# A change to a kernel

A Trainium2 kernel in raw Bass. Each change is traced through the code before it is run; then its result is given, and at the end why.

## The inputs

From the reference program:

~~~python
D_MODEL = 1024
BATCH = 1
SEQ = 512
DEPTH = 1
DEC_BATCH = 8
DEC_SEQ = 1
PAST_LEN = 4096
PAGE_SIZE = 128
D_RNN = D_MODEL
RG_BLOCKS = 16
RG_BW = D_RNN // RG_BLOCKS
CONV_W = 4
RG_C = 8.0
GLA_HEADS = 4
GLA_DK = D_MODEL // 2
GLA_DV = D_MODEL
GLA_DKH = GLA_DK // GLA_HEADS
GLA_DVH = GLA_DV // GLA_HEADS
GLA_RANK = 16
GLA_TAU = 16.0
GLA_CHUNK = 64
N_GROUPS = 4
EXP_PER_GROUP = 8
N_EXPERTS = N_GROUPS * EXP_PER_GROUP
D_EXPERT = 512
TOP_K = 2
MOE_BLOCK = 128
ALPHA = (2.0 * DEPTH) ** 0.25
BETA = (8.0 * DEPTH) ** -0.25
LN_EPS = 1e-5
RMS_EPS = 1e-6
N_IN = 2 * D_RNN + 2 * GLA_DK + 2 * GLA_DV + GLA_RANK + 2 * D_MODEL
kernel_name = 'hawk_gla_hiermoe_deepnorm_adaln_step'
F32 = jnp.float32
~~~

The reference program's inputs, by name, type and shape:

~~~text
x_prompt: float32 [1, 512, 1024]
x_sample: float32 [8, 1, 1024]
state_conv: float32 [1, 8, 3, 1024]
state_rglru: float32 [1, 8, 1024]
state_gla: float32 [1, 8, 4, 128, 256]
c_prompt: float32 [1, 1024]
c_sample: float32 [8, 1024]
w_mod: float32 [1, 1024, 6144]
b_mod: float32 [1, 6144]
w_in: float32 [1, 1024, 7184]
b_in: float32 [1, 7184]
conv_w: float32 [1, 4, 1024]
conv_b: float32 [1, 1024]
rg_wa: float32 [1, 16, 64, 64]
rg_ba: float32 [1, 1024]
rg_wx: float32 [1, 16, 64, 64]
rg_bx: float32 [1, 1024]
rg_lambda: float32 [1, 1024]
gla_wa2: float32 [1, 16, 512]
gla_ba: float32 [1, 512]
gla_norm_g: float32 [1, 256]
p_a: float32 [1, 1024, 1024]
p_b: float32 [1, 1024, 1024]
w_o: float32 [1, 1024, 1024]
ln1_g: float32 [1, 1024]
ln1_b: float32 [1, 1024]
w_grp: float32 [1, 1024, 4]
b_grp: float32 [1, 4]
w_exp: float32 [1, 1024, 32]
b_exp: float32 [1, 32]
we_gate: float32 [1, 32, 1024, 512]
we_up: float32 [1, 32, 1024, 512]
we_down: float32 [1, 32, 512, 1024]
ln2_g: float32 [1, 1024]
ln2_b: float32 [1, 1024]
~~~

## The kernel

This version passes the check below. Parts that the changes do not touch are left out, as marked.

~~~python
from contextlib import ExitStack
import concourse.bass as bass
from concourse import mybir
F32 = mybir.dt.float32
I32 = mybir.dt.int32
ACT = mybir.ActivationFunctionType
ALU = mybir.AluOpType
AX = mybir.AxisListType.X
P = 128
D = 1024
KD = D // P
T = 512
NS = 8
NT = T + NS
HALF = NT // 2
TILES = 5
ORDER = (4, 0, 1, 2, 3)
LAST_ORDER = (0, 1, 2, 3, 4)
# ... lines 19 to 22 left out
CH = 64
NCH = T // CH
RANK = 16
TAU = 16.0
NG = 4
EPG = 8
# ... lines 29 to 43 left out
LN_EPS = 1e-5
RMS_EPS = 1e-6
# ... lines 46 to 51 stand in the diff
R_CONVW = 41
R_CONVB = 45
# ... lines 54 to 56 left out
R_BIN = 49
R_MISC = 56
ROWS = 57
EARLY_MOD = 4
LATE_MOD = {("rx", 1): 4, ("rx", 3): 5, ("ry", 1): 6, ("ry", 3): 7, ("rx", 5): 8, ("rx", 7): 9, ("ry", 5): 10, ("ry", 7): 11}
def plan_jobs():
    jobs = [("pack", 0)] + [("xt", i) for i in range(TILES)] + [("modT", 0)]
# ... lines 64 to 72 left out
    jobs += [("qk", c) for c in range(8)] + [("al", 0)] + [("la", c) for c in range(HEADS)]
    for g in range(2):
        jobs += [("vs", g), ("v", 2 * g), ("v", 2 * g + 1)]
    jobs += [("kt", i) for i in range(4)]
    for n in range(NCH):
        jobs += [("ds", n), ("gg", n), ("os", n)]
    for c in range(4):
# ... lines 80 to 88 stand in the diff
            jobs.append(("lg", ORDER[p - 2]))
        jobs.append(("wo", ORDER[p]))
        if p >= 1:
            jobs.append(("ht", ORDER[p - 1]))
    jobs += [("lg", ORDER[3]), ("ht", ORDER[4]), ("lg", ORDER[4]), ("rk", 0), ("table", 0), ("plan", 0)]
    return jobs
# ... lines 95 to 102 stand in the diff
def ring_slot(t):
    if t == len(WTILES) - 1:
        return 2
    return (t + 1) % 2
def ring_plan():
    last, turns, plan = {}, {}, []
    for t in range(len(WTILES)):
# ... lines 110 to 114 left out
RING = ring_plan()
def build(nc, t, outs):
# ... lines 117 to 121 left out
    with ExitStack() as ctx:
        def sem(name):
            return ctx.enter_context(nc.semaphore(name))
        MEM = 53100
        mem = ctx.enter_context(nc.sbuf_tensor("mem", [P, MEM], F32))
        ps = ctx.enter_context(nc.psum_tensor("ps", [P, 8, 512], F32))
        def area(at, *shape):
            n = 1
            for s in shape:
                n *= s
            v = mem[:, at:at + n]
            if len(shape) == 2:
                v = v.rearrange("p (a b) -> p a b", b=shape[1])
            if len(shape) == 3:
                v = v.rearrange("p (a b c) -> p a b c", b=shape[1], c=shape[2])
            return v
        ring = [area(s * WT, KD, 512) for s in range(9)]
        B = 3 * WT
        hT = area(B, KD, NT)
        O = area(B + 4160, KD, NT)
        TB = B + 8320
# ... lines 143 to 147 left out
        G = area(6 * WT, KD, NT)
        A0 = 6 * WT + 6144
        A = area(A0, KD, NT)
        Q = area(A0 + 4160, KD, NT)
# ... lines 152 to 154 left out
        Z = area(Z0, KD, NT)
# ... lines 156 to 163 left out
        S = [area(Z0, HEADS, DVH), area(Z0 + 1040, HEADS, DVH)]
# ... lines 165 to 186 left out
        x_tok = area(X0, TILES, D)
# ... lines 188 to 201 left out
        def keep(*shape):
            n = 1
            for s in shape:
                n *= s
            v = area(small[0], *shape)
            small[0] += n
            assert small[0] <= MEM, small[0]
            return v
# ... lines 210 to 214 left out
        fp = keep(KD, ROWS)
# ... lines 216 to 228 left out
        mv = keep(4)
        wpair = keep(TILES, 2)
        fmv = keep(TILES, 4)
        xmv = fmv
        wa2 = area(2 * WT + 2048, 512)
        al = area(2 * WT + 2560, NT)
        scan_mask = area(2 * WT + 3080, NT)
# ... lines 236 to 241 stand in the diff
            for s in shape:
                n *= s
            v = area(rt[0], *shape)
            rt[0] += n
            assert rt[0] <= TB + 2944, rt[0] - TB
# ... lines 247 to 259 left out
        before = rtmp(TILES + 1, NE)
# ... lines 261 to 265 left out
        row = rtmp(3)
# ... lines 267 to 288 left out
        outrow = [area(TB + 2944, D), v_samp]
        job_done = sem("job_done")
        slot_free = [sem(f"slot_free{s}") for s in range(3)]
        w_in_slot = [sem(f"w_in_slot{s}") for s in range(3)]
# ... lines 293 to 299 stand in the diff
        mod_w_in = sem("mod_w_in")
        mod_ready = sem("mod_ready")
# ... lines 302 to 305 left out
        act_step = sem("act_step")
        dve_step = sem("dve_step")
# ... lines 308 to 323 left out
        ya_ready = sem("ya_ready")
# ... lines 325 to 341 left out
        o_done = sem("o_done")
        o_copied = sem("o_copied")
# ... lines 344 to 348 left out
        st_out = [sem(f"st_out{j}") for j in range(2)]
# ... lines 350 to 355 left out
        mod_back = sem("mod_back")
        g2_in = sem("g2_in")
# ... lines 358 to 363 stand in the diff
        lnp_in = sem("lnp_in")
        hf_ready = sem("hf_ready")
# ... lines 366 to 386 left out
        tr_done = pair("tr_done")
        acT_ready = pair("acT_ready")
# ... lines 389 to 398 stand in the diff
        sum_read = sem("sum_read")
        fin_q = sem("fin_q")
# ... lines 401 to 405 left out
        def rows(i):
            return P if i < 4 else NS
        def slot_banks(job):
            s = 2 * (INDEX[job] % 3)
            return ps[:, s:s + 2, :]
        def two_halves(job):
            return slot_banks(job)[:, :, 0:HALF]
        def halves(v):
            return v.rearrange("p (h n) -> p h n", h=2)
        def await_job(eng, job):
# ... lines 416 to 427 stand in the diff
                name, col = WTILES[n]
                s, before, _ = RING[n]
                if before is not None:
                    sp.wait_ge(w_used, before + 1)
                sp.dma_start(ring[s], t[name][0][:, col:col + 512].rearrange("(k p) n -> p k n", p=P))\
                  .then_inc(w_in_slot[s], 16)
            def load_late_mod(m):
                if m > EARLY_MOD:
                    sp.wait_ge(job_done, INDEX[("mod", m - 1)] + 1)
# ... lines 437 to 442 left out
            sp.dma_start(alpha_w[:], t["w_in"][0][:, 5120:5136].rearrange("(k p) n -> p k n", p=P)).then_inc(small_in, 16)
# ... lines 444 to 456 left out
            sp.wait_ge(job_done, INDEX[("pack", 0)] + 1)
            sp.dma_start(bias_v, t["b_in"][0:1, 3 * D:4 * D].to_broadcast([P, D])).then_inc(bias_in, 16)
            def load_state(b):
                if b >= 2:
                    sp.wait_ge(st_out[b % 2], 16 * (b // 2))
                    sp.wait_ge(job_done, INDEX[("os", b - 2)] + 1)
                else:
                    sp.wait_ge(job_done, INDEX[("kt", 3)] + 1)
# ... lines 465 to 470 left out
            sp.dma_start(vs_dram, v_samp[0:NS, :]).then_inc(vs_out, 16)
# ... lines 472 to 479 left out
            for b in range(NS):
                sp.wait_ge(st_ready, b + 1)
                if b + 1 < NS:
                    load_v(b + 1)
                sp.dma_start(new_gla_s[0, b].rearrange("h k v -> k h v"), st[b % 2]).then_inc(st_out[b % 2], 16)
                if b + 2 < NS:
                    load_state(b + 2)
                if b == 4:
# ... lines 488 to 507 stand in the diff
                if m < 2:
                    sp.dma_start(to, w.rearrange("o (p k) n -> p (o k) n", p=P)).then_inc(we_in[3 * slot + m], 16)
                else:
                    sp.dma_start(to.rearrange("p (h a) n -> p h (a n)", h=2),
                                 w.rearrange("o (h p c) n -> p (o h) (c n)", h=2, c=2)).then_inc(we_in[3 * slot + m], 16)
            def store_hf(p):
# ... lines 514 to 520 stand in the diff
            sp.wait_ge(outs_ready, 1)
            sp.dma_start(new_conv_p[0, 0], outrow[0][0:3, :]).then_inc(out_sem, 16)
# ... lines 523 to 528 left out
            sp.wait_ge(job_done, INDEX[("wo", ORDER[4])] + 1)
# ... lines 530 to 535 left out
            sp.wait_ge(job_done, INDEX[("lg", ORDER[4])] + 1)
# ... lines 537 to 545 left out
            with sp.Fori(1, NE // SLOTS + 1) as i:
                for j in range(SLOTS):
                    with sp.If(n > i * SLOTS + j):
                        e = sp.value_load(plan[0:1, bass.ds(i * SLOTS + (j + LD_EXPERT), 1)], min_val=0, max_val=NE - 1)
                        after = sp.value_load(plan[0:1, bass.ds(i * SLOTS + (j + LD_AFTER), 1)], min_val=0, max_val=NBLK)
# ... lines 551 to 557 stand in the diff
                sp.wait_ge(we_in[s], 16)
# ... lines 559 to 569 stand in the diff
                dst = y_prompt[0][i * P:i * P + r, :] if i < 4 else y_sample.rearrange("b o d -> (b o) d")
                sp.dma_start(dst, ft[i][0:r, :]).then_inc(out_sem, 16)
            sp.wait_ge(out_sem, 16 * (4 + TILES))
            sp.wait_ge(s_out, 16)
            for j in range(2):
                sp.wait_ge(st_out[j], 16 * (NS // 2))
        @block.gpsimd
        def _(pool):
            steps = [0]
            def link(ins):
                steps[0] += 1
                ins.then_inc(pool_step, 1)
                pool.wait_ge(pool_step, steps[0])
# ... lines 583 to 608 left out
            link(pool.memset(scan_mask[:, T:NT], 0.0))
            pool.sem_inc(consts, 1)
# ... lines 611 to 617 stand in the diff
            link(pool.iota(ii[:, 0:NE], pattern=[[1, NE]], base=-99, channel_multiplier=0))
            link(pool.tensor_copy(j32[:], ii[:, 0:NE]))
# ... lines 620 to 646 left out
                link(pool.memset(xg[j], 0.0))
            pool.wait_ge(idx_ready, 1)
# ... lines 649 to 655 stand in the diff
            for j in range(2):
                pool.tensor_copy(gidx[j], idx[:, j, 0:1]).then_inc(gidx_copied, 1)
# ... lines 658 to 661 left out
            pool.dma_start(g2s[0:NS, :], mod_dram[0:NS, 5 * D:6 * D]).then_inc(g2_in, 16)
# ... lines 663 to 668 left out
            def scatter(i, j):
                pool.wait_ge(moved[j], i * 16 + 16)
# ... lines 671 to 677 stand in the diff
                    yb[j], None, bounds_check=QT * PAIRS - 1, oob_is_err=False).then_inc(moved[j], 16)
            def two_blocks(i):
# ... lines 680 to 697 left out
        def _(sc):
            steps = [0]
            def link(ins):
                steps[0] += 1
                ins.then_inc(act_step, 1)
                sc.wait_ge(act_step, steps[0])
# ... lines 704 to 711 left out
            for r, m, src in packs:
                sc.dma_start(packrows[r:r + m, :], src).then_inc(pack_in, 16)
            for c0, m, src in ((0, 512, t["gla_ba"]), (512, 256, t["gla_norm_g"]), (768, RANK, b_in[:, 5120:5136])):
                sc.dma_start(packrows[R_MISC:R_MISC + 1, c0:c0 + m], src).then_inc(pack_in, 16)
# ... lines 716 to 721 left out
            await_job(sc, ("pack", 0))
            link(sc.activation(fp[:], slot_banks(("pack", 0))[:, 0, :].rearrange("p (k r) -> p k r", r=64)[:, :, 0:ROWS],
                               ACT.Copy))
            sc.sem_inc(slot_free[0], 1)
            sc.activation(cs[:], fp[:, :, R_C:R_C + 9], ACT.Silu).then_inc(cs_ready, 1)
            def copy_mod(m):
                await_job(sc, ("mod", m))
# ... lines 729 to 736 left out
                sc.sem_inc(freed(("mod", m)), 1)
            for i in range(TILES):
                if i == 0:
                    root_x(1, 2, 5)
                await_job(sc, ("xt", i))
                v = slot_banks(("xt", i)).rearrange("p h (k n) -> p (h k) n", k=4)[:, :, 0:rows(i)]
                sc.activation(hT[:, :, i * P:i * P + rows(i)], v, ACT.Copy).then_inc(freed(("xt", i)), 1)
            sc.wait_ge(early_done, 1)
            for g in range(2):
                sc.activation(mod_sb[0:9, g * 512:(g + 1) * 512], ps[32 * g:32 * g + 9, 6, :], ACT.Copy).then_inc(mod_ready, 1)
            sc.wait_ge(modT_ready, 1)
            sc.wait_ge(slot_free[INDEX[("xt", 4)] % 3], INDEX[("xt", 4)] // 3 + 1)
# ... lines 749 to 753 left out
            sc.activation(lam[:, 3, :], lam[:, 2, :], ACT.Ln, bias=1.0).then_inc(lam_a, 1)
# ... lines 755 to 757 left out
            for g in range(2):
                for c in range(4 * g, 4 * g + 4):
                    await_job(sc, ("rx", c))
                    link(sc.activation(halves(A[:, c, :]), two_halves(("rx", c)), ACT.Identity,
                                       bias=fp[:, c, R_BIN:R_BIN + 1]))
                    sc.sem_inc(freed(("rx", c)), 1)
# ... lines 764 to 768 left out
                for c in range(4 * g, 4 * g + 4):
                    await_job(sc, ("ry", c))
                    link(sc.activation(halves(O[:, c, :]), two_halves(("ry", c)), ACT.Gelu_apprx_tanh,
                                       bias=fp[:, c, R_BIN + 1:R_BIN + 2]))
                    sc.sem_inc(freed(("ry", c)), 1)
# ... lines 774 to 778 left out
                    if c >= 2:
                        sc.wait_ge(ya_ready, c - 1)
                    for name, job, row in (("r", "ra", R_BA), ("i", "ri", R_BX)):
                        await_job(sc, (job, c))
                        link(sc.activation(halves(rg[name][c % 2]), two_halves((job, c)), ACT.Sigmoid,
                                           bias=fp[:, c, row:row + 1]))
                        sc.sem_inc(freed((job, c)), 1)
# ... lines 786 to 790 left out
            for c in range(8):
                await_job(sc, ("qk", c))
                sc.activation(halves(Q[:, c, :]), two_halves(("qk", c)), ACT.Identity,
                              bias=fp[:, c, R_BIN + 2:R_BIN + 3]).then_inc(freed(("qk", c)), 1)
            await_job(sc, ("al", 0))
            link(sc.activation(halves(al[0:RANK, :]), two_halves(("al", 0))[0:RANK], ACT.Identity,
                               bias=fp[0:RANK, 6, R_MISC:R_MISC + 1]))
            sc.sem_inc(freed(("al", 0)), 1)
            sc.sem_inc(al_ready, 1)
            sc.wait_ge(ya_ready, KD)
            for c in range(HEADS):
                await_job(sc, ("la", c))
                sc.activation(halves(L[:, c, :]), two_halves(("la", c)), ACT.Identity,
                              bias=fp[:, c, R_MISC:R_MISC + 1]).then_inc(freed(("la", c)), 1)
            sc.wait_ge(nabs_ready, 1)
            link(sc.activation(EX[:], EX[:], ACT.Exp))
            sc.activation(EX[:], EX[:], ACT.Ln, bias=1.0).then_inc(log_ready, 1)
# ... lines 808 to 812 left out
            for i in range(4):
                await_job(sc, ("kt", i))
                ins = sc.activation(kout_tok[:, i, :], slot_banks(("kt", i))[:, 0, :], ACT.Copy)
                ins.then_inc(freed(("kt", i)), 1)
            sc.sem_inc(kt_ready, 1)
            def gate(c):
                await_job(sc, ("gg", c))
                sc.activation(halves(G[:, c, :]), two_halves(("gg", c)), ACT.Silu, bias=fp[:, c, R_BIN + 4:R_BIN + 5])\
                  .then_inc(freed(("gg", c)), 1)
            sc.wait_ge(mod_out, 16)
            for n in range(NCH):
                gate(n)
                sc.wait_ge(o_done, n + 1)
# ... lines 826 to 828 left out
                sc.activation(o_tok[:, n, :], ps[:, 7, :], ACT.Copy).then_inc(o_copied, 1)
            sc.wait_ge(os_added, NCH)
# ... lines 831 to 840 left out
            def merge_gate(job, c):
                dst, row = (Z, 5) if job == "ga" else (Q, 6)
                await_job(sc, (job, c))
                link(sc.activation(halves(dst[:, c, :]), two_halves((job, c)), ACT.Sigmoid,
                                   bias=fp[:, c, R_BIN + row:R_BIN + row + 1]))
                sc.sem_inc(freed((job, c)), 1)
                sc.sem_inc(sig_ready, 1)
            sc.wait_ge(o_copied, NCH)
# ... lines 849 to 851 left out
            merge_gate("ga", 0)
            normalise_two(1)
            merge_gate("ga", 1)
            normalise_two(2)
# ... lines 856 to 871 stand in the diff
                if g < 3:
                    ins.then_inc(mix_ready, 1)
# ... lines 874 to 876 left out
            sc.sem_inc(freed(("wo", 4)), 1)
            for p, i in enumerate(ORDER):
                for k in range(2):
                    sc.wait_ge(rstd_q, 2 + 2 * p + k + 1)
                    sc.activation(mv[0:rows(i), 2:3], mv[0:rows(i), 1:2], ACT.Sqrt).then_inc(rstd_a, 1)
                await_job(sc, ("ht", i))
                if p >= 2:
                    await_job(sc, ("lg", ORDER[p - 2]))
                v = slot_banks(("ht", i)).rearrange("p h (k n) -> p (h k) n", k=4)[:, :, 0:rows(i)]
                link(sc.activation(hfT[p % 2][:, :, 0:rows(i)], v, ACT.Copy))
                sc.sem_inc(freed(("ht", i)), 1)
# ... lines 888 to 901 left out
            def two_blocks(i):
                for j in range(2):
                    with sc.If(n > i * 2 + j):
                        sc.wait_ge(gu_done, i * 2 + (j + 3))
                        sc.wait_ge(act_ready[j], i + 1)
                        sc.activation(sg[j][64:128, :], ps[0:64, 2 + j, 0:QD], ACT.Silu).then_inc(sg_ready[j], 1)
# ... lines 908 to 912 left out
                        sc.activation(acT[j].rearrange("p c h s -> p (c h s)"), ps[:, 6 + j, 0:P], ACT.Copy)\
                          .then_inc(acT_ready[j], 1)
            with sc.Fori(0, NBLK // 2 // RUN) as run:
# ... lines 916 to 922 stand in the diff
                    for k in range(2):
                        sc.activation(share[p][k][0:r, 0:r], ident[0:r, 0:r], ACT.Copy, scale=wpair[0:r, i, k:k + 1])\
                          .then_inc(share_ready, 1)
            for p, i in enumerate(LAST_ORDER):
                r = rows(i)
# ... lines 928 to 930 left out
        def _(v):
            steps = [0]
            def link(ins):
                steps[0] += 1
                ins.then_inc(dve_step, 1)
                v.wait_ge(dve_step, steps[0])
# ... lines 937 to 943 left out
            def layer_rstd(r, answer):
                roots[0] += 1
                v.wait_ge(answer, roots[0])
# ... lines 947 to 953 stand in the diff
                link(v.tensor_scalar_add(xmv[0:r, i, 1:2], xmv[0:r, i, 1:2], LN_EPS))
            def x_normal(i):
                r = rows(i)
                if i >= 2:
                    await_job(v, ("xt", i - 2))
                link(v.tensor_scalar(xn[i % 2][0:r, :], x_tok[0:r, i, :], xmv[0:r, i, 0:1], xmv[0:r, i, 3:4],
# ... lines 960 to 978 left out
            for g in range(2, 4):
                v.tensor_copy(mod_sb[0:9, g * 512:(g + 1) * 512], ps[32 * g:32 * g + 9, 6, :]).then_inc(mod_ready, 1)
            await_job(v, ("modT", 0))
# ... lines 982 to 984 left out
            v.sem_inc(freed(("modT", 0)), 1)
            v.sem_inc(modT_ready, 1)
            v.wait_ge(slot_free[INDEX[("xt", 4)] % 3], INDEX[("xt", 4)] // 3 + 1)
# ... lines 988 to 1000 left out
            def conv(c):
                v.wait_ge(rx_ready, c + 1)
                if c >= 2:
                    await_job(v, ("ri", c - 2))
# ... lines 1005 to 1014 left out
            def recur(c):
# ... lines 1016 to 1030 left out
                v.sem_inc(ya_ready, 1)
# ... lines 1032 to 1036 left out
            v.wait_ge(freed(("la", 3)), INDEX[("la", 3)] // 3 + 1)
            v.wait_ge(freed(("la", 2)), INDEX[("la", 2)] // 3 + 1)
            v.wait_ge(freed(("la", 1)), INDEX[("la", 1)] // 3 + 1)
# ... lines 1040 to 1055 left out
            def take_v(j):
                await_job(v, ("v", j))
# ... lines 1058 to 1060 left out
                v.sem_inc(freed(("v", j)), 1)
                v.sem_inc(v_ready, 1)
            def take_v_samples(g):
                await_job(v, ("vs", g))
# ... lines 1065 to 1068 left out
                v.sem_inc(freed(("vs", g)), 1)
# ... lines 1070 to 1087 left out
            def add_samples(n):
                await_job(v, ("os", n))
                link(v.tensor_tensor(o_samp, o_samp, slot_banks(("os", n))[:, 0, 0:DVH], ALU.add))
                v.sem_inc(freed(("os", n)), 1)
                v.sem_inc(os_added, 1)
            for n in range(NCH):
                q = 64 * (n % 2)
                v.wait_ge(at_done, n + 1)
                if n >= 2:
                    v.wait_ge(o_done, n - 1)
# ... lines 1098 to 1106 left out
                await_job(v, ("ds", n))
                if n >= 1:
                    v.wait_ge(o_done, n)
# ... lines 1110 to 1117 left out
                v.sem_inc(freed(("ds", n)), 1)
# ... lines 1119 to 1134 left out
            def gate_outputs(m):
                await_job(v, ("ot", m))
                for d in range(2):
                    if m < 4:
                        o = slot_banks(("ot", m))[:, d, :].rearrange("p (h i) -> p h i", h=HEADS)
                        g = G[:, d:KD:2, P * m:P * m + P]
                    else:
                        o = slot_banks(("ot", m))[:, d, 0:P].rearrange("p (h i) -> p h i", h=HEADS)[:, :, 0:NS]
                        g = G[:, d:KD:2, T:NT]
                    link(v.scalar_tensor_tensor(g, o, fp[:, 4 + d, R_MISC:R_MISC + 1], g, ALU.mult, ALU.mult))
# ... lines 1145 to 1166 stand in the diff
            def modvec(k, i):
                if k == 3:
                    return g2b if i < 4 else g2s[0:NS, :]
                return bc[:, k, :] if i < 4 else mod_s[0:NS, k, :]
            def add_route_bias(i):
                r = rows(i)
                await_job(v, ("lg", i))
# ... lines 1174 to 1176 left out
                v.sem_inc(freed(("lg", i)), 1)
            v.wait_ge(lnp_in, 32)
            for p, i in enumerate(ORDER):
# ... lines 1180 to 1186 left out
                else:
                    await_job(v, ("wo", i))
                    link(v.tensor_tensor(uh, slot_banks(("wo", i))[0:r], modvec(0, i).rearrange("p (h n) -> p h n", h=2),
                                         ALU.mult))
                    v.sem_inc(freed(("wo", i)), 1)
# ... lines 1192 to 1201 left out
                if p >= 2:
                    v.wait_ge(hf_out[p % 2], 16 * (p // 2))
                    await_job(v, ("ht", ORDER[p - 2]))
# ... lines 1205 to 1231 left out
            for i in range(TILES):
                gb = g_eq[:, i, :].unsqueeze(2).to_broadcast([P, NG, EPG])
# ... lines 1234 to 1251 left out
            await_job(v, ("rk", 0))
# ... lines 1253 to 1296 left out
            await_job(v, ("table", 0))
# ... lines 1298 to 1303 left out
            await_job(v, ("plan", 0))
# ... lines 1305 to 1312 left out
            def take_result(i, j):
                v.wait_ge(dn_done, i * 2 + (j + 3))
                v.wait_ge(moved[j], i * 16 + 16)
                v.tensor_copy(yb[j], ps[:, 4 + j, 0:QD]).then_inc(y_ready[j], 1)
# ... lines 1317 to 1334 left out
            for k in range(2):
                v.tensor_scalar_mul(share[0][k], ident, wpair[:, LAST_ORDER[0], k:k + 1]).then_inc(first_share, 1)
# ... lines 1337 to 1363 left out
        def _(pe):
            def start(job):
                n = INDEX[job]
                if n >= 3:
                    pe.wait_ge(slot_free[n % 3], n // 3)
                return slot_banks(job)
            def done(ins):
                ins.then_inc(job_done, 1)
            tiles = [0]
            def weight_tile():
                s, _, turn = RING[tiles[0]]
                tiles[0] += 1
                pe.wait_ge(w_in_slot[s], 16 * turn)
                return ring[s]
            def tile_used():
                pe.sem_inc(w_used, 1)
# ... lines 1380 to 1386 left out
            def project(job, w, col, m, src):
                out = start(job)
                for h in range(2):
                    ins = project_half(out, h, w, col, m, src)
                done(ins)
# ... lines 1392 to 1446 left out
            def last_of_tile(job):
                pe.wait_ge(job_done, INDEX[job] + 1)
                tile_used()
# ... lines 1450 to 1515 left out
            for n in range(NCH):
                q, tile = 64 * (n % 2), n // 2
                cols = slice(n * CH, (n + 1) * CH)
# ... lines 1519 to 1532 left out
                gate = start(("gg", n))
                project_half(gate, 0, w, (n % 4) * P, P, hT)
                pe.wait_ge(attm_ready, n + 1)
                if n >= 1:
                    pe.wait_ge(s_ready, n)
                    pe.wait_ge(o_copied, n)
# ... lines 1539 to 1548 left out
                ins.then_inc(o_done, 1)
# ... lines 1550 to 1560 left out
            def turn_outputs(m):
                pe.wait_ge(on_ready, min(8 * m + 8, 8 * 4) // 2 + (1 if m == 4 else 0))
                out = start(("ot", m))
                for d in range(2):
                    if m == 4:
                        ins = pe.transpose(out[:, d, 0:P], o_samp[:, d * P:d * P + P], ident[:])
                        continue
                    to = out[:, d, :].rearrange("p (h n i) -> p h n i", h=HEADS, n=2)
                    for n in range(2):
                        for h in range(2):
# ... lines 1571 to 1591 stand in the diff
                    ins = pe.transpose(out[0:m, k // 4, (k % 4) * P:(k % 4 + 1) * P], src[:, k, :], ident[:])
                done(ins)
            def turn_hf(p):
                i = ORDER[p]
                r = rows(i)
# ... lines 1597 to 1602 left out
            def logits(p):
                i = ORDER[p]
                r = rows(i)
                pe.wait_ge(hfT_ready, p + 1)
                out = start(("lg", i))
                for k in range(KD):
# ... lines 1609 to 1615 stand in the diff
                out = start(("wo", i))
                if i == 4:
                    for k in range(KD):
                        for g in range(4):
                            ins = pe.matmul(out[32 * g:32 * g + NS, 0, 0:256], Z[:, k, T:NT],
# ... lines 1621 to 1651 left out
            for k in range(3):
                ins = pe.matmul(out[0:1, 0, k * NBLK:(k + 1) * NBLK], plan_f[:, k:k + 1], ident[:, 0:NBLK],
# ... lines 1654 to 1660 stand in the diff
            def gate_up(j, slot):
                for k in range(KD):
                    for q in range(QT):
                        w = ring[UNITS[slot][q // 2]]
                        ins = pe.matmul(ps[CAP * q:CAP * q + CAP, 2 + j, 0:QD], xT[j][:, k, :],
# ... lines 1666 to 1684 left out
            def finish(i, j):
# ... lines 1686 to 1689 left out
                for slot in range(SLOTS):
                    with pe.If(lies == slot):
                        pe.wait_ge(we_in[3 * slot + 2], key // SLOT_KEYS * 16)
                        down(j, slot)
            def start_block(i, j):
# ... lines 1695 to 1698 left out
                for slot in range(SLOTS):
                    with pe.If(lies == slot):
                        for m in range(2):
                            pe.wait_ge(we_in[3 * slot + m], key // SLOT_KEYS * 16)
                        gate_up(j, slot)
                pe.wait_ge(xg_in[1 - j], i * 16 + 16 * (1 + j))
                pe.wait_ge(xT_ready[1 - j], i + (1 + j))
                transpose_rows(1 - j)
# ... lines 1707 to 1713 stand in the diff
                                       ident[0:64, 0:64])
                ins.then_inc(tr_done[j], 1)
# ... lines 1716 to 1735 left out
            with pe.If(last[0] > last[1]):
                finish(last[0] - 1, 0)
# ... lines 1738 to 1744 stand in the diff
                    for k in range(2):
                        ins = pe.matmul(ps[0:r, 2 * (p % 4) + h, :], share[p][k][0:r, 0:r], yp[i][0:r, k, 512 * h:512 * h + 512],
                                        start=(k == 0), stop=(k == 1))
                    ins.then_inc(sum_done, 1)
_INS = ["x_prompt", "x_sample", "state_conv", "state_rglru", "state_gla", "c_prompt", "c_sample", "w_mod", "b_mod",
        "w_in", "b_in", "conv_w", "conv_b", "rg_wa", "rg_ba", "rg_wx", "rg_bx", "rg_lambda", "gla_wa2", "gla_ba",
# ... lines 1751 to 1768 left out
~~~

## The check

Each version is built for the chip and then run in the instruction-level simulator with its race detector on. The run must end, and the outputs must be finite and agree with the reference within bounds. A version can fail by a data race, a semaphore race, a deadlock, NaN or inf, wrong values, a read of memory that it has not written, or a refusal by the build. The simulator fills memory that was never written with NaN and refuses most reads of bytes that still belong to an earlier tile.

## Change 1, to the kernel above

~~~diff
--- before.py
+++ after.py
@@ -46,6 +46,11 @@
 BIG = 1e30
 MAX = 3.4e38
 WT = KD * 512
+MERGE = (("ga", 1), ("gb", 0), ("gb", 1), ("pa", 0), ("pa", 1), ("pb", 0), ("pb", 1))
+PRODUCTS = 7
+ONE, SIX, FIVE, SEVEN, TWO, THREE, FOUR = range(1, PRODUCTS + 1)
+AFTER_PA = PRODUCTS * 5
+AFTER_PB = PRODUCTS * 7
 R_C = 0
 R_CONVST = 9
 R_H0 = 33
@@ -80,9 +85,7 @@
         jobs.append(("ga", c))
         if c:
             jobs.append(("ot", c - 1))
-    jobs += [("pa", 0), ("ot", 3), ("pa", 1), ("ot", 4), ("pa", 2), ("pa", 3)]
-    for a, b, g in (("ga", "pa", 1), ("gb", "pb", 0), ("gb", "pb", 1)):
-        jobs += [(a, c) for c in range(4 * g, 4 * g + 4)] + [(b, c) for c in range(4 * g, 4 * g + 4)]
+    jobs += [("ot", 3), ("ot", 4)]
     jobs += [("rlT", 0), ("hlT", 0)]
     for p in range(TILES):
         if p >= 2:
@@ -95,8 +98,8 @@
 JOBS = plan_jobs()
 INDEX = {job: n for n, job in enumerate(JOBS)}
 WTILES = ([("w_in", c) for c in (0, 1024, 512, 1536, 2048, 2560, 3072, 3584, 4096, 4608)]
-          + [("w_in", 5136), ("p_a", 0), ("w_in", 5136 + 512), ("p_a", 512)]
-          + [("w_in", 6160), ("p_b", 0), ("w_in", 6160 + 512), ("p_b", 512)]
+          + [("w_in", 5136), ("w_in", 5136 + 512), ("w_in", 6160), ("w_in", 6160 + 512)]
+          + [("p_a", 0), ("p_a", 512), ("p_b", 0), ("p_b", 512)]
           + [("w_o", 0), ("w_o", 512)])
 MOD_TILES = 0
 EARLY = 512 * EARLY_MOD
@@ -236,6 +239,11 @@
         v_samp = keep(D)
         g2s = v_samp
         q_base = keep(1)
+        lhs_sum = [area(B + 4160 + 1024 * j, 4, 256) for j in range(4)]
+        rhs_sum = [area(TB + 1040 * j, 4, HALF) for j in range(3)] + [keep(4, HALF)]
+        u2 = keep(2, HALF)
+        c22 = area(TB + 3120, 2, HALF)
+        part = v_samp[:, 0:2 * HALF].rearrange("p (j n) -> p j n", j=2)
         rt = [TB]
         def rtmp(*shape):
             n = 1
@@ -293,7 +301,7 @@
         w_used = sem("w_used")
         rows_clear = sem("rows_clear")
         pack_in = sem("pack_in")
-        x_in = [sem(f"x_in{i}") for i in range(TILES)]
+        rows_in = [sem(f"rows_in{i}") for i in range(TILES)]
         early_in = [sem(f"early_in{k}") for k in range(KD)]
         early_done = sem("early_done")
         bmod_in = sem("bmod_in")
@@ -358,6 +366,12 @@
         yb_ready = sem("yb_ready")
         sig_ready = sem("sig_ready")
         z_ready = sem("z_ready")
+        product_done = sem("product_done")
+        sums_ready = sem("sums_ready")
+        p1_copied = sem("p1_copied")
+        p_taken = sem("p_taken")
+        c11_taken = sem("c11_taken")
+        c_taken = sem("c_taken")
         s_out = sem("s_out")
         mix_ready = sem("mix_ready")
         outs_ready = sem("outs_ready")
@@ -389,10 +403,7 @@
         dn_done = sem("dn_done")
         y_ready = pair("y_ready")
         started = sem("started")
-        pe_turns = sem("pe_turns")
-        pool_turns = sem("pool_turns")
-        sp_turns = sem("sp_turns")
-        yp_in = [sem(f"yp_in{i}") for i in range(TILES)]
+        turned = sem("turned")
         first_share = sem("first_share")
         share_ready = sem("share_ready")
         sum_done = sem("sum_done")
@@ -416,12 +427,18 @@
             eng.wait_ge(job_done, INDEX[job] + 1)
         def freed(job):
             return slot_free[INDEX[job] % 3]
+        def product_bank(b):
+            return ps[:, 2 * b:2 * b + 2, 0:HALF]
+        def merged(s):
+            name, g = MERGE[s]
+            return (Z if name in ("ga", "pa") else Q), 4 * g
+        EARLY_T, LATE_T = slice(0, HALF), slice(HALF, NT)
         block = ctx.enter_context(nc.Block())
         @block.sync
         def _(sp):
             for i in range(4):
-                sp.dma_start(x_tok[:, i, :], t["x_prompt"][0, i * P:(i + 1) * P, :]).then_inc(x_in[i], 16)
-            sp.dma_start(x_tok[0:NS, 4, :], t["x_sample"].rearrange("b o d -> (b o) d")).then_inc(x_in[4], 16)
+                sp.dma_start(x_tok[:, i, :], t["x_prompt"][0, i * P:(i + 1) * P, :]).then_inc(rows_in[i], 16)
+            sp.dma_start(x_tok[0:NS, 4, :], t["x_sample"].rearrange("b o d -> (b o) d")).then_inc(rows_in[4], 16)
             for k in range(KD):
                 sp.dma_start(early_w[k], t["w_mod"][0, k * P:(k + 1) * P, 0:EARLY]).then_inc(early_in[k], 16)
             def load_tile(n):
@@ -488,20 +505,18 @@
                     load_tile(MOD_TILES + 10)
             sp.wait_ge(s_ready, NCH)
             sp.dma_start(new_gla_p[0, 0].rearrange("h k v -> k h v"), S[NCH % 2]).then_inc(s_out, 16)
-            load_tile(MOD_TILES + 11)
-            load_tile(MOD_TILES + 12)
-            load_tile(MOD_TILES + 13)
-            load_tile(MOD_TILES + 14)
-            sp.wait_ge(job_done, INDEX[("pa", 7)] + 1)
+            for n in range(11, 17):
+                load_tile(n)
+            sp.wait_ge(o_done, NCH)
+            load_tile(len(WTILES) - 1)
+            load_tile(17)
+            sp.wait_ge(product_done, AFTER_PA)
             sp.dma_start(bc.rearrange("p v d -> p (v d)"), mod_dram[8:9, 2 * D:5 * D].to_broadcast([P, 3 * D]))\
               .then_inc(mod_back, 16)
             sp.wait_ge(yb_ready, 2 * TILES)
             for v, name in enumerate(("ln1_g", "ln1_b")):
                 sp.dma_start(lnp[:, v, :], t[name][0:1, :].to_broadcast([P, D])).then_inc(lnp_in, 16)
-            sp.wait_ge(o_done, NCH)
-            load_tile(len(WTILES) - 1)
-            for n in range(MOD_TILES + 15, len(WTILES) - 1):
-                load_tile(n)
+            load_tile(18)
             def load_expert(slot, m, e):
                 w = t[("we_gate", "we_up", "we_down")[m]][0, bass.ds(e, 1) if not isinstance(e, int) else slice(e, e + 1)]
                 to = ring[UNITS[slot][m]]
@@ -514,7 +529,7 @@
                 i = ORDER[p]
                 sp.wait_ge(hf_ready, p + 1)
                 sp.dma_start(hf_dram[i * P:i * P + rows(i), :], hf[p % 2][0:rows(i), :]).then_inc(hf_out[p % 2], 16)
-            sp.wait_ge(job_done, INDEX[("pb", 7)] + 1)
+            sp.wait_ge(product_done, AFTER_PB)
             sp.dma_start(mod_s[0:NS].rearrange("p v d -> p (v d)"), mod_dram[0:NS, 2 * D:5 * D]).then_inc(mod_back, 16)
             for m in range(3):
                 load_expert(0, m, 0)
@@ -551,7 +566,7 @@
                         for m in range(3):
                             if m != 1:
                                 sp.wait_ge(gu_done if m == 0 else dn_done, after + 2)
-                                sp.sem_inc(sp_turns, 1)
+                                sp.sem_inc(turned, 1)
                             sp.wait_ge(we_in[3 * j + m], i * 16)
                             load_expert(j, m, e)
             for s in range(3 * SLOTS):
@@ -559,11 +574,11 @@
             for j, at in ((0, N_EVEN), (1, N_ODD)):
                 m = sp.value_load(plan[0:1, at:at + 1], min_val=0, max_val=NBLK // 2)
                 sp.wait_ge(moved[j], m * 16 + 16)
-                sp.sem_inc(sp_turns, 1)
+                sp.sem_inc(turned, 1)
             for i in LAST_ORDER:
                 r = rows(i)
                 sp.dma_start(yp[i][0:r], pair_dram[2 * P * i:2 * P * i + 2 * r, :].rearrange("(p k) d -> p k d", k=2))\
-                  .then_inc(yp_in[i], 16)
+                  .then_inc(rows_in[i], 16)
             for p, i in enumerate(LAST_ORDER):
                 sp.wait_ge(y_out_ready, p + 1)
                 r = rows(i)
@@ -611,7 +626,7 @@
             pool.wait_ge(mod_out, 16)
             link(pool.memset(area(GE, 1128 + DVH), 0.0))
             pool.sem_inc(qz_clear, 1)
-            pool.wait_ge(yb_ready, 2 * TILES)
+            pool.wait_ge(z_ready, 2)
             ii = iota_i.bitcast(I32)
             link(pool.iota(ii[:, 0:NG], pattern=[[1, NG]], base=-99, channel_multiplier=0))
             link(pool.tensor_copy(j4[:], ii[:, 0:NG]))
@@ -649,7 +664,7 @@
             for j in range(2):
                 pool.wait_ge(hf_out[j], 16 * (3 - j))
             def gather(j):
-                pool.sem_inc(pool_turns, 1)
+                pool.sem_inc(turned, 1)
                 pool.indirect_dma_start(xg[j], None, hf_dram.rearrange("t (q d) -> (t q) d", q=QT),
                                         bass.IndirectOffsetOnAxis(ap=gidx[j][:, 0:1], axis=0),
                                         bounds_check=QT * NT - 1, oob_is_err=False).then_inc(xg_in[j], 16)
@@ -671,7 +686,7 @@
                 pool.tensor_copy(sidx[j], column(i * 2 + j, 1)).then_inc(sidx_copied, 1)
                 pool.wait_ge(sidx_copied, i * 2 + (j + 1))
                 pool.wait_ge(y_ready[j], i + 2)
-                pool.sem_inc(pool_turns, 1)
+                pool.sem_inc(turned, 1)
                 pool.indirect_dma_start(
                     pair_dram.rearrange("t (q d) -> (t q) d", q=QT),
                     bass.IndirectOffsetOnAxis(ap=sidx[j][:, 0:1], axis=0),
@@ -856,16 +871,35 @@
             merge_gate("ga", 2)
             normalise_two(3)
             normalise_rows(o_samp, 2 * NCH).then_inc(on_ready, 1)
-            for c in range(3, 8):
-                merge_gate("ga", c)
-            for c in range(8):
-                merge_gate("gb", c)
+            merge_gate("ga", 3)
+            for s in range(len(MERGE)):
+                sc.wait_ge(product_done, PRODUCTS * s + ONE)
+                if s:
+                    sc.wait_ge(c_taken, 2 * s)
+                sc.activation(u2, product_bank(0), ACT.Copy).then_inc(p1_copied, 1)
+                if MERGE[s][0] not in ("ga", "gb"):
+                    continue
+                dst, c0 = merged(s)
+                row = R_BIN + (5 if MERGE[s][0] == "ga" else 6)
+                bias = [fp[:, c, row:row + 1] for c in range(c0, c0 + 4)]
+                sc.wait_ge(product_done, PRODUCTS * s + TWO)
+                for j in range(2):
+                    ins = sc.activation(dst[:, c0 + j, EARLY_T], product_bank(0)[:, j, :], ACT.Sigmoid, bias=bias[j])
+                ins.then_inc(c11_taken, 1)
+                sc.wait_ge(c_taken, 2 * s + 1)
+                for j in range(2):
+                    sc.activation(dst[:, c0 + j, LATE_T], dst[:, c0 + j, LATE_T], ACT.Sigmoid, bias=bias[j])
+                sc.wait_ge(c_taken, 2 * s + 2)
+                for j in range(2, 4):
+                    ins = sc.activation(dst[:, c0 + j, :], dst[:, c0 + j, :], ACT.Sigmoid, bias=bias[j])
+                link(ins)
+                sc.sem_inc(sig_ready, 4)
             for k, (job, m) in enumerate((("rlT", 11), ("hlT", 9))):
                 await_job(sc, (job, 0))
                 link(sc.activation(outrow[k][0:m, :].rearrange("p (h n) -> p h n", h=2), slot_banks((job, 0))[0:m], ACT.Copy))
                 sc.sem_inc(freed((job, 0)), 1)
                 sc.sem_inc(outs_ready, 1)
-            sc.wait_ge(z_ready, KD)
+            sc.wait_ge(z_ready, 2)
             await_job(sc, ("wo", 4))
             for g in range(4):
                 ins = sc.activation(lt[0:NS, g * 256:(g + 1) * 256], slot_banks(("wo", 4))[32 * g:32 * g + NS, 0, 0:256], ACT.Copy)
@@ -916,7 +950,7 @@
                 with sc.If(n > run * (2 * RUN)):
                     with sc.Fori(0, RUN) as step:
                         two_blocks(run * RUN + step)
-            sc.wait_ge(yp_in[LAST_ORDER[0]], 16)
+            sc.wait_ge(rows_in[LAST_ORDER[0]], 32)
             for p, i in enumerate(LAST_ORDER):
                 r = rows(i)
                 if p:
@@ -947,7 +981,7 @@
                 link(v.reciprocal(mv[0:r, 3:4], mv[0:r, 2:3]))
             def x_stats(i):
                 r = rows(i)
-                v.wait_ge(x_in[i], 16)
+                v.wait_ge(rows_in[i], 16)
                 for h in range(2):
                     link(v.bn_stats(stats[0:r, h, :], x_tok[0:r, i, 512 * h:512 * h + 512]))
                 link(v.bn_aggr(xmv[0:r, i, 0:2], stats[0:r].rearrange("p a b -> p (a b)")))
@@ -1145,22 +1179,103 @@
                     v.sem_inc(yb_ready, 1)
                 v.sem_inc(freed(("ot", m)), 1)
             v.wait_ge(freed(("gg", 7)), INDEX[("gg", 7)] // 3 + 1)
+            SOURCE = {"ga": hT, "gb": hT, "pa": A, "pb": G}
+            def lhs_quarters(s):
+                slot, _, turn = RING[11 + s]
+                v.wait_ge(w_in_slot[slot], 16 * turn)
+                w = ring[slot]
+                return w[:, 0:4, 0:256], w[:, 4:8, 0:256], w[:, 0:4, 256:512], w[:, 4:8, 256:512]
+            def rhs_quarters(s):
+                x = SOURCE[MERGE[s][0]]
+                return x[:, 0:4, EARLY_T], x[:, 0:4, LATE_T], x[:, 4:8, EARLY_T], x[:, 4:8, LATE_T]
+            def turns_source(s):
+                return s == 0 or SOURCE[MERGE[s][0]] is not SOURCE[MERGE[s - 1][0]]
+            def near_sums(s):
+                if s:
+                    v.wait_ge(product_done, PRODUCTS * (s - 1) + SEVEN)
+                l11, l12, l21, l22 = lhs_quarters(s)
+                link(v.tensor_tensor(lhs_sum[0], l21, l22, ALU.add))
+                link(v.tensor_tensor(lhs_sum[1], lhs_sum[0], l11, ALU.subtract))
+                if turns_source(s):
+                    r11, r12, r21, r22 = rhs_quarters(s)
+                    link(v.tensor_tensor(rhs_sum[0], r12, r11, ALU.subtract))
+                    link(v.tensor_tensor(rhs_sum[1], r22, rhs_sum[0], ALU.subtract))
+                v.sem_inc(sums_ready, 1)
+                link(v.tensor_tensor(lhs_sum[2], l11, l21, ALU.subtract))
+                if turns_source(s):
+                    link(v.tensor_tensor(rhs_sum[2], r22, r12, ALU.subtract))
+            def far_sums(s):
+                if s:
+                    v.wait_ge(product_done, PRODUCTS * (s - 1) + THREE)
+                l11, l12, l21, l22 = lhs_quarters(s)
+                link(v.tensor_tensor(lhs_sum[3], l12, lhs_sum[1], ALU.subtract))
+                if turns_source(s):
+                    if s:
+                        v.wait_ge(product_done, PRODUCTS * (s - 1) + FOUR)
+                    r11, r12, r21, r22 = rhs_quarters(s)
+                    link(v.tensor_tensor(rhs_sum[3], r21, rhs_sum[1], ALU.subtract))
+                v.sem_inc(sums_ready, 1)
+            def take_product(s, n):
+                v.wait_ge(product_done, PRODUCTS * s + n)
+            def merge_tile(s):
+                gate = MERGE[s][0] in ("ga", "gb")
+                dst, c0 = merged(s)
+                low, high = slice(c0, c0 + 2), slice(c0 + 2, c0 + 4)
+                corner = dst[:, high, LATE_T] if gate else c22
+                def weigh(rows, cols, value):
+                    link(v.tensor_tensor(dst[:, rows, cols], dst[:, rows, cols], value, ALU.mult))
+                def join(rows, cols):
+                    if MERGE[s][0] == "pb":
+                        link(v.tensor_tensor(Z[:, rows, cols], Z[:, rows, cols], Q[:, rows, cols], ALU.add))
+                v.wait_ge(p1_copied, s + 1)
+                take_product(s, SIX)
+                link(v.tensor_tensor(u2, u2, product_bank(1), ALU.add))
+                take_product(s, FIVE)
+                link(v.tensor_tensor(corner, u2, product_bank(2), ALU.add))
+                v.sem_inc(p_taken, 1)
+                take_product(s, SEVEN)
+                link(v.tensor_tensor(corner, corner, product_bank(3), ALU.add))
+                v.sem_inc(p_taken, 1)
+                if not gate:
+                    v.wait_ge(sig_ready, c0 + (4 if MERGE[s][0] == "pa" else 12))
+                    weigh(high, LATE_T, c22)
+                    join(high, LATE_T)
+                if s + 1 < len(MERGE):
+                    near_sums(s + 1)
+                if not gate:
+                    take_product(s, TWO)
+                    weigh(low, EARLY_T, product_bank(0))
+                    v.sem_inc(c11_taken, 1)
+                    join(low, EARLY_T)
+                take_product(s, THREE)
+                late = dst[:, low, LATE_T] if gate else part
+                link(v.tensor_tensor(late, u2, product_bank(2), ALU.add))
+                v.sem_inc(c_taken, 1)
+                if not gate:
+                    weigh(low, LATE_T, part)
+                    join(low, LATE_T)
+                take_product(s, FOUR)
+                early = dst[:, high, EARLY_T] if gate else part
+                link(v.tensor_tensor(early, u2, product_bank(3), ALU.add))
+                v.sem_inc(c_taken, 1)
+                if not gate:
+                    weigh(high, EARLY_T, part)
+                    join(high, EARLY_T)
+                if s + 1 < len(MERGE):
+                    far_sums(s + 1)
             for m in range(3):
                 gate_outputs(m)
-            for c in range(KD):
-                v.wait_ge(sig_ready, c + 1)
-                await_job(v, ("pa", c))
-                link(v.tensor_tensor(halves(Z[:, c, :]), halves(Z[:, c, :]), two_halves(("pa", c)), ALU.mult))
-                v.sem_inc(freed(("pa", c)), 1)
-                if c < 2:
-                    gate_outputs(3 + c)
-            for c in range(KD):
-                v.wait_ge(sig_ready, KD + c + 1)
-                await_job(v, ("pb", c))
-                link(v.tensor_tensor(halves(Q[:, c, :]), halves(Q[:, c, :]), two_halves(("pb", c)), ALU.mult))
-                v.sem_inc(freed(("pb", c)), 1)
-                link(v.tensor_tensor(Z[:, c, :], Z[:, c, :], Q[:, c, :], ALU.add))
-                v.sem_inc(z_ready, 1)
+            for j in range(2):
+                v.wait_ge(st_out[j], 16 * (NS // 2))
+            await_job(v, ("ot", 3))
+            near_sums(0)
+            far_sums(0)
+            gate_outputs(3)
+            gate_outputs(4)
+            for s in range(len(MERGE)):
+                merge_tile(s)
+                if s >= 5:
+                    v.sem_inc(z_ready, 1)
             v.wait_ge(mod_back, 32)
             link(v.tensor_scalar_add(bc[:, 2, :], bc[:, 2, :], 1.0))
             link(v.tensor_scalar_add(mod_s[0:NS, 2, :], mod_s[0:NS, 2, :], 1.0))
@@ -1571,21 +1686,59 @@
                             ins = pe.transpose(to[:, 2 * h:2 * h + 2, n, :],
                                                o_tok[:, 2 * m + n, DVH * h + P * d:DVH * h + P * d + P], ident[:])
                 done(ins)
-            for a, b, src, ready in (("ga", "pa", A, ya_ready), ("gb", "pb", G, yb_ready)):
-                for g in range(2):
-                    w = weight_tile()
-                    for c in range(4 * g, 4 * g + 4):
-                        project((a, c), w, (c % 4) * P, P, hT)
-                        if a == "ga" and 1 <= c < 4:
-                            turn_outputs(c - 1)
-                    last_of_tile((a, 4 * g + 3))
-                    w = weight_tile()
-                    pe.wait_ge(ready, KD if a == "ga" else 2 * TILES)
-                    for c in range(4 * g, 4 * g + 4):
-                        project((b, c), w, (c % 4) * P, P, src)
-                        if a == "ga" and c < 2:
-                            turn_outputs(3 + c)
-                    last_of_tile((b, 4 * g + 3))
+            w = weight_tile()
+            for c in range(4):
+                project(("ga", c), w, c * P, P, hT)
+                if c:
+                    turn_outputs(c - 1)
+            last_of_tile(("ga", 3))
+            turn_outputs(3)
+            turn_outputs(4)
+            def product(b, lhs, rhs, opens):
+                for j in range(2):
+                    for k in range(4):
+                        ins = pe.matmul(product_bank(b)[:, j, :], lhs[:, k, j * P:(j + 1) * P], rhs[:, k, :],
+                                        start=(opens and k == 0), stop=(k == 3), skip_group_check=not opens)
+                ins.then_inc(product_done, 1)
+            def jobs_in_slot(s):
+                return sum(1 for n in range(INDEX[("rlT", 0)]) if n % 3 == s)
+            for s in range(len(MERGE)):
+                x = {"ga": hT, "gb": hT, "pa": A, "pb": G}[MERGE[s][0]]
+                w = weight_tile()
+                if MERGE[s] == ("pa", 0):
+                    pe.wait_ge(ya_ready, KD)
+                if MERGE[s] == ("pb", 0):
+                    pe.wait_ge(yb_ready, 2 * TILES)
+                if s:
+                    pe.wait_ge(c11_taken, s)
+                else:
+                    pe.wait_ge(slot_free[0], jobs_in_slot(0))
+                product(0, w[:, 0:4, 0:256], x[:, 0:4, EARLY_T], True)
+                if s == 0:
+                    pe.wait_ge(slot_free[1], jobs_in_slot(1))
+                pe.wait_ge(sums_ready, 2 * s + 1)
+                product(1, lhs_sum[1], rhs_sum[1], True)
+                if s:
+                    pe.wait_ge(c_taken, 2 * s - 1)
+                else:
+                    pe.wait_ge(slot_free[2], jobs_in_slot(2))
+                product(2, lhs_sum[0], rhs_sum[0], True)
+                if s:
+                    pe.wait_ge(c_taken, 2 * s)
+                else:
+                    pe.wait_ge(o_copied, NCH)
+                pe.wait_ge(sums_ready, 2 * s + 2)
+                product(3, lhs_sum[2], rhs_sum[2], True)
+                pe.wait_ge(p1_copied, s + 1)
+                product(0, w[:, 4:8, 0:256], x[:, 4:8, EARLY_T], False)
+                pe.wait_ge(p_taken, 2 * s + 1)
+                product(2, lhs_sum[3], x[:, 4:8, LATE_T], False)
+                pe.wait_ge(p_taken, 2 * s + 2)
+                product(3, w[:, 4:8, 256:512], rhs_sum[3], False)
+                pe.wait_ge(product_done, PRODUCTS * (s + 1))
+                tile_used()
+            pe.wait_ge(c11_taken, len(MERGE))
+            pe.wait_ge(c_taken, 2 * len(MERGE) - 1)
             for job, src, m in (("rlT", rl, 11), ("hlT", hl, 9)):
                 out = start((job, 0))
                 for k in range(KD):
@@ -1609,7 +1762,7 @@
                     ins = pe.matmul(out[0:r, 0, 0:NG + NE], hfT[p % 2][:, k, 0:r], route_w[:, k, :],
                                     start=(k == 0), stop=(k == KD - 1))
                 done(ins)
-            pe.wait_ge(z_ready, KD)
+            pe.wait_ge(z_ready, 2)
             wo = [weight_tile(), weight_tile()]
             for p, i in enumerate(ORDER):
                 r = rows(i)
@@ -1654,7 +1807,7 @@
                                 start=True, stop=True)
             done(ins)
             def transpose_rows(j):
-                pe.sem_inc(pe_turns, 1)
+                pe.sem_inc(turned, 1)
                 for c in range(2):
                     ins = pe.transpose(ps[:, j, c * P:(c + 1) * P], xg[j][:, c * P:(c + 1) * P], ident[:])
                 ins.then_inc(xt_done[j], 1)
@@ -1707,7 +1860,7 @@
             def turn_act(i, j):
                 pe.wait_ge(act_ready[j], i + 2)
                 pe.wait_ge(acT_ready[j], i + 1)
-                pe.sem_inc(pe_turns, 1)
+                pe.sem_inc(turned, 1)
                 for c in range(2):
                     ins = pe.transpose(ps[:, 6 + j, c * 64:(c + 1) * 64],
                                        act[j][0:64, :].rearrange("s (p c) -> s c p", c=2)[:, c, :],
@@ -1738,7 +1891,7 @@
             for p, i in enumerate(LAST_ORDER):
                 r = rows(i)
                 pe.wait_ge(share_ready if p else first_share, 2 * p if p else 2)
-                pe.wait_ge(yp_in[i], 16)
+                pe.wait_ge(rows_in[i], 32)
                 if p >= 4:
                     pe.wait_ge(sum_read, p - 3)
                 for h in range(2):
~~~

### Trace

1. The diff, hunk by hunk.
- Constants: `MERGE` (7 tiles), `PRODUCTS = 7`, order numbers ONE=1, SIX=2, FIVE=3, SEVEN=4, TWO=5, THREE=6, FOUR=7; `AFTER_PA = 35`, `AFTER_PB = 49`.
- Jobs: the `pa`, `gb`, `pb` jobs and the second half of `ga` go.
- `WTILES` is reordered, still 20 entries.
- New areas: `lhs_sum` over O, `rhs_sum[0..2]` and `c22` over TB, kept `rhs_sum[3]` and `u2`, and `part` inside `v_samp`.
- Semaphores: `x_in` and `yp_in` become `rows_in`; three turn counters become `turned`; six new ones are added.
- SP: load order and the two waits before `bc` and `mod_s` change.
- Pool: its wait becomes `z_ready >= 2`.
- ACT: seven merge rounds replace the gate loops.
- DVE: sums, `merge_tile`, and `z_ready` counted to 2.
- PE: seven products per tile, then `c11_taken`/`c_taken` waits before `rlT`.

2. Arithmetic. With A = W^T, `l11, l12, l21, l22` are A11, A12, A21, A22. `lhs_sum` holds S1=A21+A22, S2=S1-A11, S3=A11-A21, S4=A12-S2. `rhs_sum` holds T1=B12-B11, T2=B22-T1, T3=B22-B12 and B21-T2, the negated T4. Bank pair 0 ends as P1+P2 (C11). `u2` is P1+P6. Pair 2 ends as P5+P3, so `u2` plus it is C12. Pair 3 is P7 plus A22·(B21-T2), so `u2` plus it is C21. The corner is u2+P5+P7 (C22). All four match the seven-product scheme.

3. PSUM accumulation. `product_bank(b)[:, j, :]` puts each j in its own bank, 260 fp32 of 512. The opening product has `start` at k=0. The later one has no start, so by the Trainium skill's PSUM page it adds where the bits are set. No other matmul opens a group in that bank between the two. Each DVE operation has one PSUM input. These places close.

4. Does PE overwrite a product being read? Pair 0: `pe.wait_ge(p1_copied, s + 1)` precedes P2, and `c11_taken >= s` precedes the next P1. Pair 1: the next P6 waits `sums_ready >= 2s+1`, incremented in `near_sums(s)`, which DVE runs after the linked read of `product_bank(1)`. Pair 2: P3 waits `p_taken >= 2s+1`, and the next P5 waits `c_taken >= 2s-1`. Pair 3: P4 waits `p_taken >= 2s+2`, and the next P7 waits `c_taken >= 2s`. For s=0 the slot counts and `o_copied` stand in. Closed.

5. Sum buffers. `near_sums(s)` waits product 7(s-1)+4, so P6, P5 and P7 have finished with sums 0 to 2. `far_sums(s)` waits THREE for `lhs_sum[3]`, and FOUR before `rhs_sum[3]`. For s=3 (hT to A), s=2's products reach 18 and then 21 before the writes. Closed.

6. Deadlock? For s=0, DVE issues both sums, then PE runs P1, P6, P5, P7; ACT copies P1; PE runs P2; DVE's `p_taken` 1 and 2 release P3 and P4. For s=3, `near_sums(4)` needs tile 15, which waits for tile 13, used at s=2. For s=6, tile 17 waits for tile 15, used at s=4. SP's `product_done >= 35` wait stands after the load of tile 17 and needs only s=4. Tile 18 waits for tile 16 (s=5). Tile 19 goes to slot 2 after `o_done`. No cycle appears.

7. Gate counts. Four `merge_gate("ga", ...)` calls give `sig_ready` 4, then 8, 12 and 16. The waits are pa: 4 and 8, pb: 12 and 16. In gate rounds ACT waits c_taken 2s+1 and 2s+2 before its in-place sigmoids. They agree.

8. `rows_in[i]`: 16 from the x load, waited by DVE at 16, then 16 more from the late yp load, waited at 32. SP reaches the yp load only after the whole pipeline. `turned` has three incrementing engines, but no printed line waits on it. No fault is found here.

9. `u2`: ACT overwrites it after `c_taken >= 2s`. DVE's last read is the linked add that precedes that count. Closed.

10. `outrow[0]` covers TB+2944 to TB+3968, overlapping `rhs_sum[2]` (to TB+3120) and `c22` (TB+3120 to TB+3640). ACT writes it after job `rlT`, which PE issues after the s=6 products and after `c_taken >= 13`. `weigh(high, LATE_T, c22)` is linked before that count. This overlap closes.

11. `outrow[1]` is `v_samp`, and `part = v_samp[:, 0:2 * HALF]` is its first 520 columns on all partitions. In s=6 (`pb`, not a gate) DVE does: `u2 + product_bank(2)` into `part`, `c_taken` to 13, `weigh(low, LATE_T, part)`, `join`; wait product 49; `u2 + product_bank(3)` into `part`, `c_taken` to 14, `weigh(high, EARLY_T, part)`, `join`.

12. What orders ACT's write of `outrow[1]` after those accesses? At s=6 ACT waits `product_done >= 43` and `c_taken >= 12`, copies `u2`, and takes `continue`. Next it awaits `rlT`, writes `outrow[0]`, awaits `hlT`, and writes `outrow[1][0:9, :]`, all 1024 columns on partitions 0 to 8.

13. Does PE carry the order? Before `rlT` it waits `product_done >= 49`, `c11_taken >= 7` and `c_taken >= 2 * len(MERGE) - 1`, which is 13. Count 13 precedes DVE's first weigh read and its second write and read of `part`. `start` for `rlT` and `hlT` waits only slot counts from jobs before `rlT`; the merge rounds increment no `slot_free`. The transpose loop contains no other wait. Nothing in this chain needs 14 or `z_ready`.

14. So ACT's write to partitions 0 to 8, columns 0 to 519 of `v_samp`, is unordered with the DVE reads of `part` after counts 13 and 14 and with the second DVE write. ACT's own `z_ready >= 2` wait stands after the `outrow` loop, too late to help. Product 49 enables the DVE add and starts PE towards `rlT`, so both sides run from the same point. If ACT won, new_rglru rows or merge values could be spoiled; even otherwise the accesses have no order.

15. Remaining places. Pool's scratch writes wait for `z_ready` 2, after the last merge. The placement of `st`, `o_samp`, `rl`, `hl`, `bc` and `lnp` and the kept space total stand in lines left out, so they are not judged.

16. Weighing. The algebra, PSUM hand-overs and slot loads hold. The missing order between ACT's `outrow[1]` write and DVE's `part` accesses exists on every schedule, whichever side finishes first. The forecast is a data race in SBUF, reported by the race detector at the `hlT` copy or the last weigh. Unseen placements could bring an earlier fault, with less weight.

Verdict before the run: it fails with a data race (chance of passing: 6 in 100).

### Result

The version failed with a data race.

~~~text
RaceCondition: Single-core race (core 0)
WRITE(mem) without proper synchronization with prior op READ(mem) which is DVE instruction #441, but this WRITE is only synchronized with DVE instructions through #437.
Prior Instruction I-2723 : DVE TensorTensor out=[dt.float32@mem_set+38000:[[53100, 128], [520, 2], [1, 260]]] in=[dt.float32@mem_set+38000:[[53100, 128], [520, 2], [1, 260]], dt.float32@mem_set+50402:[[53100, 128], [1, 520]]] op=AluOpType.mult  update:S[dve_step]++1
Current Instruction I-1305 : ACT Activation wait:S[job_done]>=105 out=[dt.float32@mem_set+50402:[[53100, 9], [1, 1024]]] in=[dt.float32@ps_set+2048:[[4096, 9], [1, 1024]], 0, 1, 0] func=ActivationFunctionType.Copy  update:S[act_step]++1
~~~

## Trying a fix

Steps 11 to 14 found it. The message's ACT write at 50402, 9 partitions of 1024, is `outrow[1]`; the unsynchronized DVE #441 read is `weigh(high, EARLY_T, part)`, its output 38000 being 34880 + 6·520. Count 14 precedes that read, so only `z_ready` 2, waited before the `outrow` loop, covers it.

~~~diff
--- before.py
+++ after.py
@@ -895,4 +895,5 @@
                 link(ins)
                 sc.sem_inc(sig_ready, 4)
+            sc.wait_ge(z_ready, 2)
             for k, (job, m) in enumerate((("rlT", 11), ("hlT", 9))):
                 await_job(sc, (job, 0))
@@ -900,5 +901,4 @@
                 sc.sem_inc(freed((job, 0)), 1)
                 sc.sem_inc(outs_ready, 1)
-            sc.wait_ge(z_ready, 2)
             await_job(sc, ("wo", 4))
             for g in range(4):
~~~

DVE raises `z_ready` to 2 after `merge_tile(6)`, whose linked accesses of `part` and `c22` are then complete, so both `outrow` copies follow them. No cycle is added: the last merge needs ACT's seventh `p1_copied` and `sig_ready` 16, both given before the moved wait. No count or space changes. The remaining risk is a later fault hidden by this one, in the placements left out or in the shared `rows_in` and `turned` semaphores. Chance of passing: 82 in 100.

The patched version passed the check.

The run confirms that moving the wait clears the race and that no second fault shows in the simulator; the patched version was not run on a chip. The patch cures the fault, and all seven merge rounds stay. It gives up the overlap of the `rlT` copy with the last tile's end. The try's "only `z_ready` 2, waited before the `outrow` loop" is too strong: the same wait just before the `hlT` copy would also cover it.

## Why change 1 failed

The rule is that a count releases another engine only from the work ahead of its increment. Count 13 of `c_taken` frees bank pair 2 for PE's next jobs, and it was raised before DVE had finished with `part`. The reads of the first weigh and the second add's write were therefore open too, beside the reported pair.

Before the change the merge used no scratch in `v_samp`, so the `hlT` copy needed no order after it, and ACT's `z_ready` wait could stand after the copies.

By the Trainium skill's overview, engines run in parallel and unsynced access to the same memory is a real hazard. A chip could therefore lose values on partitions 0 to 8; how often is not run.

The trace in hindsight. The forecast was right. Steps 11 to 13 decided it: `part` lies in `outrow[1]`, and the PE chain stops at count 13.

Step 3 says "Each DVE operation has one PSUM input". False: the operations in `near_sums`, `far_sums` and `join`, and the weighs by `part` or `c22`, have none; the true count is at most one.

Step 14's "new_rglru rows" rests on left-out lines, since no printed line names what is stored from `outrow[1]`. Step 15's unseen placements are settled only for the simulator, by the patched version. The trace named no second fault, and the run showed none.

To carry over. When scratch is placed inside a buffer that another engine later fills, follow the wait chain to that write. Check that it covers the scratch's last read or write, and does not stop at a count raised before that access, such as one that frees a PSUM bank.
